# A change to a kernel

A Trainium2 kernel in raw Bass for eight cores. Each change is traced through the code before it is run; then its result is given, and at the end why.

## The inputs

From the reference program:

~~~python
D_MODEL = 1024
BATCH = 8
SEQ = 4096
DEPTH = 1
CHUNK = 64
D_MIX = D_MODEL
HEAD_DIM = 64
SGU_HEADS = 8
SGU_WIDTH = SGU_HEADS * HEAD_DIM
SGU_BLOCK = 128
FOX_HEADS = 8
FOX_WIDTH = FOX_HEADS * HEAD_DIM
Q_BLOCK = 128
D_FF = 2816
EPS = 1e-6
N_OUT_GROUPS = SGU_HEADS + FOX_HEADS
SPLITS = (SGU_WIDTH, 2 * SGU_WIDTH, 2 * SGU_WIDTH + FOX_WIDTH,
          2 * SGU_WIDTH + 2 * FOX_WIDTH, 2 * SGU_WIDTH + 3 * FOX_WIDTH)
IN_COLS = 2 * SGU_WIDTH + 3 * FOX_WIDTH + FOX_HEADS
def setup_inputs(seed: int = 0) -> dict:
    key = jax.random.key(seed)
    ks = jax.random.split(key, 24)
    n = lambda k, shape, s: jax.random.normal(k, shape, jnp.float32) * s
    L = DEPTH
    return {
        "x": jax.random.normal(ks[0], (BATCH, SEQ, D_MODEL), jnp.float32),
        "ffn1_norm_g": 1.0 + n(ks[1], (L, D_MODEL), 0.02),
        "ffn1_w1": n(ks[2], (L, D_MODEL, D_FF), D_MODEL ** -0.5),
        "ffn1_w3": n(ks[3], (L, D_MODEL, D_FF), D_MODEL ** -0.5),
        "ffn1_w2": n(ks[4], (L, D_FF, D_MODEL), D_FF ** -0.5),
        "mix_norm_g": 1.0 + n(ks[5], (L, D_MODEL), 0.02),
        "w_in": n(ks[6], (L, D_MODEL, IN_COLS), D_MODEL ** -0.5),
        "fox_f_bias": 2.0 + n(ks[7], (L, FOX_HEADS), 0.1),
        "sgu_ln_g": 1.0 + n(ks[8], (L, SGU_WIDTH), 0.02),
        "sgu_ln_b": n(ks[9], (L, SGU_WIDTH), 0.02),
        "sgu_w_s": n(ks[10], (L, SGU_HEADS, SGU_BLOCK, SGU_BLOCK), SGU_BLOCK ** -0.5),
        "sgu_b_s": 1.0 + n(ks[11], (L, SGU_HEADS, SGU_BLOCK), 0.1),
        "mix_out_g": 1.0 + n(ks[12], (L, D_MIX), 0.02),
        "w_out": n(ks[13], (L, D_MIX, D_MODEL), D_MIX ** -0.5),
        "ffn2_norm_g": 1.0 + n(ks[14], (L, D_MODEL), 0.02),
        "ffn2_w1": n(ks[15], (L, D_MODEL, D_FF), D_MODEL ** -0.5),
        "ffn2_w3": n(ks[16], (L, D_MODEL, D_FF), D_MODEL ** -0.5),
        "ffn2_w2": n(ks[17], (L, D_FF, D_MODEL), D_FF ** -0.5),
        "final_norm_g": 1.0 + n(ks[18], (D_MODEL,), 0.02),
    }
~~~

## The kernel

This version passes the check below. Parts that the changes do not touch are left out, as marked.

~~~python
import numpy as np
from contextlib import ExitStack
import concourse.bass as bass
import concourse.mybir as mybir
from concourse.bass_utils import run_bass_kernel_spmd
F32 = mybir.dt.float32
BF16 = mybir.dt.bfloat16
AF = mybir.ActivationFunctionType
ALU = mybir.AluOpType
AX = mybir.AxisListType
D = 1024
DFF = 2816
NFF = 22
# ... lines 14 to 21 stand in the diff
    def __init__(self, nc):
        def sem(name):
            return nc.alloc_semaphore("F_s_" + name)
        self.cst, self.ident = sem("cst"), sem("ident")
        self.wg, self.w2 = [sem("wg0"), sem("wg1")], sem("w2")
        self.xin = [sem("xin0"), sem("xin1")]
        self.xr = [sem("xr%d" % i) for i in range(NX)]
        self.st = [sem("st%d" % i) for i in range(NX)]
        self.sq, self.std, self.rstd, self.hbf = sem("sq"), sem("std"), sem("rstd"), sem("hbf")
        self.tp, self.hT = sem("tp"), sem("hT")
        self.pa, self.pb, self.sil, self.aT = sem("pa"), sem("pb"), sem("sil"), sem("aT")
        self.py, self.xadd = sem("py"), sem("xadd")
        self.sq2, self.std2, self.rstd2, self.fin = sem("sq2"), sem("std2"), sem("rstd2"), sem("fin")
def ffn_phase(nc, F, S, src, dst, gd, w1d, w3d, w2d, identd, epsd, fgd, ph):
    NT = S // 512
    NSUB = S // 128
# ... lines 38 to 41 left out
    with ExitStack() as es:
        def sb(name, shape, dt):
            return es.enter_context(nc.sbuf_tensor("%s_%s" % (ph, name), shape, dt))
        def ps(name, shape, dt):
            return es.enter_context(nc.psum_tensor("%s_%s" % (ph, name), shape, dt))
# ... lines 47 to 49 left out
        xin = [sb("xin%d" % i, [128, D], F32) for i in range(2)]
        hbf = [sb("hbf%d" % i, [128, D], BF16) for i in range(2)]
        ssq = sb("ssq", [128, NSUB], F32)
        std = sb("std", [128, NSUB], F32)
        rstd = sb("rstd", [128, NSUB], F32)
        hT = sb("hT", [128, 8, 512], BF16)
        ident = sb("ident", [128, 128], BF16)
        gfm = sb("gfm", [128, 8], F32)
        eps = sb("eps", [128, 1], F32)
# ... lines 59 to 67 left out
        tp = [ps("tp%d" % i, [128, 8, 128], BF16) for i in range(2)]
        pa = [ps("pa%d" % i, [128, 512], F32) for i in range(2)]
        pb = [ps("pb%d" % i, [128, 512], F32) for i in range(2)]
        py = [ps("py%d" % i, [128, 512], F32) for i in range(2)]
        s_cst, s_ident, s_wg, s_w2 = F.cst, F.ident, F.wg, F.w2
        s_xin, s_xr, s_st = F.xin, F.xr, F.st
        s_sq, s_std, s_rstd, s_hbf, s_tp, s_hT = F.sq, F.std, F.rstd, F.hbf, F.tp, F.hT
# ... lines 75 to 77 left out
        def sp_prog(e):
# ... lines 79 to 82 left out
            def load_x(g):
                if g >= 2:
                    e.wait_ge(s_hbf, g - 1)
                e.dma_start(out=xin[g % 2][:, :], in_=src[(g - g0) * 128:(g - g0 + 1) * 128, :]).then_inc(s_xin[g % 2], 16)
# ... lines 87 to 119 left out
        def pe_prog(e):
            def transposes(g):
                e.wait_ge(s_hbf, g + 1)
                if g >= 2:
                    e.wait_ge(s_hT, g - 1)
                for k in range(8):
                    ins = e.transpose(out=tp[g % 2][:, k, :], in_=hbf[g % 2][:, k * 128:(k + 1) * 128], identity=ident[:, :])
                ins.then_inc(s_tp, 1)
# ... lines 128 to 167 left out
            def norm(g):
                e.wait_ge(s_xin[g % 2], 16 * (g // 2 + 1))
                if g >= 2:
                    e.wait_ge(s_tp, g - 1)
                e.activation(out=hbf[g % 2][:, :], in_=xin[g % 2][:, :], func=AF.Square,
                             accum_out=ssq[:, g - g0:g - g0 + 1]).then_inc(s_sq, 1)
                e.wait_ge(s_sq, g + 1)
                e.activation(out=std[:, g - g0:g - g0 + 1], in_=ssq[:, g - g0:g - g0 + 1], func=AF.Sqrt, scale=1.0 / D,
                             bias=eps[:, 0:1]).then_inc(s_std, 1)
# ... lines 177 to 203 left out
        def dve_prog(e):
            def norm(g):
                e.wait_ge(s_std, g + 1)
                e.reciprocal(out=rstd[:, g - g0:g - g0 + 1], in_=std[:, g - g0:g - g0 + 1]).then_inc(s_rstd, 1)
                e.wait_ge(s_rstd, g + 1)
                e.tensor_scalar(out=hbf[g % 2][:, :], in0=xin[g % 2][:, :], scalar1=rstd[:, g - g0:g - g0 + 1], scalar2=None,
                                op0=ALU.mult).then_inc(s_hbf, 1)
            def evac(g):
                s = g % 4
                e.wait_ge(s_tp, g + 1)
                e.tensor_tensor(out=hT[:, :, s * 128:(s + 1) * 128], in0=tp[g % 2][:, :, :],
                                in1=gfm[:, :].unsqueeze(2).to_broadcast([128, 8, 128]), op=ALU.mult).then_inc(s_hT, 1)
# ... lines 216 to 257 left out
def b0_phase(nc, dr, Wo, wsT, B2c):
    with ExitStack() as es:
        def sb(name, shape, dt):
            return es.enter_context(nc.sbuf_tensor("B0_" + name, shape, dt))
        def sem(name):
            return nc.alloc_semaphore("B0_s_" + name)
# ... lines 264 to 267 left out
        lnb = sb("lnb", [128, 8, 64], F32)
# ... lines 269 to 271 left out
        prs = es.enter_context(nc.psum_tensor("B0_prs", [128, 8], F32))
        s_ld, s_wo, s_ws, s_prs, s_rs, s_b2 = sem("ld"), sem("wo"), sem("ws"), sem("prs"), sem("rs"), sem("b2")
        def sp_prog(e):
# ... lines 275 to 278 left out
            e.dma_start(out=lnb[:, :, :], in_=dr["lnb"].rearrange("p (h c) -> p h c", c=64)).then_inc(s_ld, 16)
            e.dma_start(out=bsT[:, :], in_=dr["bsT"]).then_inc(s_ld, 16)
            e.wait_ge(s_ld, 96)
        def dve_prog(e):
            e.wait_ge(s_ld, 96)
            for kc in range(8):
                e.tensor_scalar(out=Wo[:, kc, :], in0=wost[:, kc, :], scalar1=ogfm[:, kc:kc + 1], scalar2=None,
                                op0=ALU.mult).then_inc(s_wo, 1)
            e.memset(onesb[:, :], 1.0).then_inc(s_ws, 1)
            e.tensor_tensor(out=wsT[:, :, :], in0=wsf[:, :, :], in1=smk[:, :].unsqueeze(1).to_broadcast([128, 8, 128]),
                            op=ALU.mult).then_inc(s_ws, 1)
# ... lines 290 to 292 left out
            e.tensor_tensor(out=B2c[:, :, :], in0=lnb[:, :, :], in1=rs[:, :].unsqueeze(2).to_broadcast([128, 8, 64]),
                            op=ALU.mult).then_inc(s_b2, 1)
            e.wait_ge(s_b2, 1)
            e.tensor_tensor(out=B2c[:, :, :], in0=B2c[:, :, :], in1=bsT[:, :].unsqueeze(2).to_broadcast([128, 8, 64]),
                            op=ALU.add).then_inc(s_b2, 1)
            e.wait_ge(s_b2, 2)
            e.wait_ge(s_wo, 8)
        def pe_prog(e):
            e.wait_ge(s_ws, 2)
            for h in range(8):
                ins = mm(e, prs[:, h:h + 1], wsT[:, h, :], onesb[:, 0:1], True, True)
            ins.then_inc(s_prs, 1)
        with nc.Block() as block:
# ... lines 306 to 314 stand in the diff
        def ps(name, shape, dt):
            return es.enter_context(nc.psum_tensor("B1_" + name, shape, dt))
# ... lines 317 to 331 stand in the diff
        one8 = sb("one8", [8, 1], F32)
        qst = sb("qst", [128, 4, 512], BF16)
        kst = sb("kst", [128, 4, 512], BF16)
        vst = sb("vst", [128, 4, 4, 192], BF16)
        yst = sb("yst", [128, 4, 512], BF16)
        augq = sb("augq", [8, 6, 512], BF16)
        augk = sb("augk", [8, 6, 512], BF16)
# ... lines 339 to 408 stand in the diff
            e.wait_ge(s_kd, 128 * NCH)
            for q in (s_qa, s_ka, s_vd, s_yd):
# ... lines 411 to 420 stand in the diff
                if g >= 2:
                    e.wait_ge(s_hT, g - 1)
# ... lines 423 to 569 stand in the diff
                    ys = slice((y % 4) * 128, (y % 4 + 1) * 128)
# ... lines 571 to 611 stand in the diff
                        e.wait_ge(s_ka, 16 * c)
# ... lines 613 to 688 stand in the diff
            block.vector(dve_prog)
            block.gpsimd(pool_prog)
            block.sync(sp_prog)
def wpart_slots(NCH):
    at, tail = {}, {}
    for c in range(NCH):
        left = 32 if c > 0 else 0
        nxt = 0
        for h in range(8):
# ... lines 698 to 707 left out
def b2_phase(nc, S, x1, x2, qTd, kTd, vd, ysTd, dr, Wo):
    NCH = S // 512
    NSUB = S // 128
    NV = NSUB // 8
    NU = 8 * NCH
    with ExitStack() as es:
        def sb(name, shape, dt):
            return es.enter_context(nc.sbuf_tensor("B2_" + name, shape, dt))
        def ps(name, shape, dt):
            return es.enter_context(nc.psum_tensor("B2_" + name, shape, dt))
        def sem(name):
            return nc.alloc_semaphore("B2_s_" + name)
# ... lines 720 to 726 left out
        X = [sb("X%d" % i, [128, 512], BF16) for i in range(2)]
# ... lines 728 to 737 left out
        s_cst, s_zq, s_zk = sem("cst"), sem("zq"), sem("zk")
# ... lines 739 to 743 left out
        s_S, s_P, s_PV, s_O = sem("S"), sem("P"), sem("PV"), sem("O")
# ... lines 745 to 893 left out
        def dve_prog(e):
# ... lines 895 to 917 left out
            for u in range(NU):
# ... lines 919 to 932 left out
                e.tensor_tensor(out=X[u % 2][:, :], in0=Ocp[u % 2][:, :], in1=Ocp[u % 2][:, :], op=ALU.mult).then_inc(s_X, 1)
# ... lines 934 to 942 left out
def build_nc(S=4096):
    nc = bass.Bass("TRN2", target_bir_lowering=False)
    NSUB = S // 128
# ... lines 946 to 951 left out
    f1w1 = din("f1w1", [128, 8, DFF])
    f1w3 = din("f1w3", [128, 8, DFF])
    f1w2 = din("f1w2", [128, NFF, D])
    f2g = din("f2g", [128, 8])
    f2w1 = din("f2w1", [128, 8, DFF])
    f2w3 = din("f2w3", [128, 8, DFF])
    f2w2 = din("f2w2", [128, NFF, D])
    fg = din("fg", [128, D])
# ... lines 960 to 966 stand in the diff
    out = nc.dram_tensor("out", [S, D], F32, kind="ExternalOutput").ap()
    x1 = dint("x1s", [S, D], F32)
    x2 = dint("x2s", [S, D], F32)
    qTd = dint("qTd", [8, 70, S], BF16)
    kTd = dint("kTd", [8, 70, S], BF16)
    vd = dint("vd", [NSUB, 128, 768], BF16)
    ysTd = dint("ysTd", [512, S], BF16)
    F = FfnSems(nc)
    ffn_phase(nc, F, S, x, x1, f1g, f1w1, f1w3, f1w2, ident, epsd, None, "A")
    with ExitStack() as es:
        Wo = es.enter_context(nc.sbuf_tensor("Wo", [128, 8, D], BF16))
        wsT = es.enter_context(nc.sbuf_tensor("wsT", [128, 8, 128], BF16))
        B2c = es.enter_context(nc.sbuf_tensor("B2c", [128, 8, 64], F32))
# ... lines 980 to 984 left out
def fm(v, n):
    return np.ascontiguousarray(np.asarray(v, np.float32).reshape(n, 128).T)
def wl(w, n):
    w = np.asarray(w, np.float32)
    return np.ascontiguousarray(w.reshape(n, 128, w.shape[1]).transpose(1, 0, 2))
def make_inmaps(inp, S, ncores):
# ... lines 991 to 995 left out
    b2b = np.zeros((128, 128), np.float32)
    b2b[64:, 64:] = 1.0 / 64
    b2b[:64, 64:] = EPS / 64
    shared = {
        "f1g": fm(g("ffn1_norm_g")[0], 8), "f1w1": wl(g("ffn1_w1")[0], 8), "f1w3": wl(g("ffn1_w3")[0], 8),
        "f1w2": wl(g("ffn1_w2")[0], NFF),
        "f2g": fm(g("ffn2_norm_g")[0], 8), "f2w1": wl(g("ffn2_w1")[0], 8), "f2w3": wl(g("ffn2_w3")[0], 8),
        "f2w2": wl(g("ffn2_w2")[0], NFF),
# ... lines 1004 to 1010 stand in the diff
        "ws": np.ascontiguousarray(g("sgu_w_s")[0].transpose(2, 0, 1)),
        "bsT": np.ascontiguousarray(g("sgu_b_s")[0].T),
        "og": fm(g("mix_out_g")[0], 8), "wo": wl(g("w_out")[0], 8),
        "nmask": -30000.0 * (pi[:, None] > pi[None, :]).astype(np.float32),
        "smask": ((pi[None, :] // 64) >= (pi[:, None] // 64)).astype(np.float32),
        "b2a": b2a, "b2b": b2b,
    }
    xs = g("x")
# ... lines 1019 to 1025 left out
def kernel(**inputs):
    S = 4096
# ... lines 1028 to 1035 left out
~~~

## The check

Each version is built for the chip and then run in the instruction-level simulator with its race detector on. The run must end, and the outputs must be finite and agree with the reference within bounds. A version can fail by a data race, a semaphore race, a deadlock, NaN or inf, wrong values, a read of memory that it has not written, or a refusal by the build. The simulator fills memory that was never written with NaN and refuses most reads of bytes that still belong to an earlier tile.

## Change 1, to the kernel above

~~~diff
--- before.py
+++ after.py
@@ -14,8 +14,6 @@
 NX = 3
 EPS = 1e-6
 INC = 2568
-GC1 = 0.044715
-GC2 = 1.5957691216057308
 def mm(e, out, lhsT, rhs, first, last):
     return e.matmul(out, lhsT=lhsT, rhs=rhs, start=first, stop=last)
 class FfnSems:
@@ -306,9 +304,14 @@
             block.tensor(pe_prog)
             block.vector(dve_prog)
             block.sync(sp_prog)
+NSLOT = 21
+def sub_at(T, off, NCH):
+    c, r = divmod(T - off, NSLOT)
+    return 4 * c + r // 2 if 0 <= c < NCH and r in (0, 2, 4, 6) else None
 def b1_phase(nc, S, src, qTd, kTd, vd, ysTd, dr, wsT, B2c):
     NCH = S // 512
     NSUB = S // 128
+    TEND = NSLOT * NCH + 12
     with ExitStack() as es:
         def sb(name, shape, dt):
             return es.enter_context(nc.sbuf_tensor("B1_" + name, shape, dt))
@@ -317,15 +320,16 @@
         def sem(name):
             return nc.alloc_semaphore("B1_s_" + name)
         Win = sb("Win", [128, 8, INC], BF16)
-        xin = [sb("xin%d" % i, [128, D], F32) for i in range(2)]
+        xin = [sb("xin%d" % i, [128, D], F32) for i in range(4)]
         hbf = [sb("hbf%d" % i, [128, D], BF16) for i in range(2)]
+        sqj = sb("sqj", [128, D], BF16)
         ssq = sb("ssq", [128, NSUB], F32)
-        std = sb("std", [128, NSUB], F32)
+        ms = sb("ms", [128, NSUB], F32)
         rstd = sb("rstd", [128, NSUB], F32)
+        mhalf = sb("mhalf", [128, 8], F32)
         hT2 = [sb("hT%d" % i, [128, 8, 512], BF16) for i in range(2)]
         ident = sb("ident", [128, 128], BF16)
-        gfm = sb("gfm", [128, 8], F32)
-        eps = sb("eps", [128, 1], F32)
+        gbc = sb("gbc", [128, D], F32)
         lng = sb("lng", [128, 512], F32)
         fb = sb("fb", [8, 1], F32)
         nfb = sb("nfb", [8, 1], F32)
@@ -339,70 +343,77 @@
         ef = sb("ef", [8, 512], F32)
         lf = sb("lf", [8, 512], F32)
         Fc = [sb("Fc%d" % i, [8, 512], F32) for i in range(2)]
-        tmpU = [sb("tmpU%d" % i, [128, 512], F32) for i in range(3)]
-        tmpV = [sb("tmpV%d" % i, [128, 512], F32) for i in range(3)]
-        gu = [sb("gu%d" % i, [128, 512], F32) for i in range(3)]
-        gv = [sb("gv%d" % i, [128, 512], F32) for i in range(3)]
-        nbf = [sb("nbf%d" % i, [128, 8, 64], BF16) for i in range(3)]
+        gu = [sb("gu%d" % i, [128, 512], F32) for i in range(4)]
+        gv = [sb("gv%d" % i, [128, 512], F32) for i in range(2)]
+        t1 = [sb("t1%d" % i, [128, 512], F32) for i in range(2)]
+        nbf = [sb("nbf%d" % i, [128, 8, 64], BF16) for i in range(2)]
+        yb = [sb("yb%d" % i, [128, 512], F32) for i in range(2)]
+        yy = [sb("yy%d" % i, [128, 512], F32) for i in range(3)]
+        ysq = [sb("ysq%d" % i, [128, 512], F32) for i in range(2)]
         yn = [sb("yn%d" % i, [128, 512], BF16) for i in range(2)]
-        vsum, vssq, mu, m2, var, sdv, rstdv, nmr = [sb(n, [128, NSUB], F32) for n in
-                                                    ("vsum", "vssq", "mu", "m2", "var", "sdv", "rstdv", "nmr")]
+        bst = sb("bst", [128, 6], F32)
+        mv = sb("mv", [128, NSUB, 2], F32)
+        lv = sb("lv", [128, NSUB], F32)
+        lr = sb("lr", [128, NSUB], F32)
         gss = sb("gss", [128, NSUB, 8], F32)
-        gsd = sb("gsd", [128, NSUB, 8], F32)
+        gm = sb("gm", [128, NSUB, 8], F32)
         gr = sb("gr", [128, NSUB, 8], F32)
         tp = [ps("tp%d" % i, [128, 8, 128], BF16) for i in range(2)]
-        pA = [ps("pA%d" % i, [128, 512], F32) for i in range(2)]
-        pB = [ps("pB%d" % i, [128, 512], F32) for i in range(2)]
+        pP = [ps("pP%d" % i, [128, 512], F32) for i in range(4)]
         pM = ps("pM", [128, 8, 64], F32)
         pT = ps("pT", [128, 4, 128], BF16)
-        s_cst, s_ident, s_win, s_init = sem("cst"), sem("ident"), sem("win"), sem("init")
-        s_xin = [sem("xin0"), sem("xin1")]
-        s_sq, s_std, s_rstd, s_hbf, s_tp, s_hT = sem("sq"), sem("std"), sem("rstd"), sem("hbf"), sem("tp"), sem("hT")
-        s_qk, s_q, s_k = sem("qk"), sem("q"), sem("k")
+        s_cst, s_ident, s_init = sem("cst"), sem("ident"), sem("init")
+        s_win = [sem("win%d" % i) for i in range(4)]
+        s_xin = [sem("xin%d" % i) for i in range(4)]
+        s_sq, s_ms, s_rstd, s_hbf, s_tp, s_hT = sem("sq"), sem("ms"), sem("rstd"), sem("hbf"), sem("tp"), sem("hT")
+        s_grp, s_ev, s_k = sem("grp"), sem("ev"), sem("k")
         s_qd, s_kd, s_qa, s_ka, s_vd, s_yd = sem("qd"), sem("kd"), sem("qa"), sem("ka"), sem("vd"), sem("yd")
-        s_f, s_ef, s_lf, s_F, s_Fx, s_aug = sem("f"), sem("ef"), sem("lf"), sem("F"), sem("Fx"), sem("aug")
-        s_pv, s_v = sem("pv"), sem("v")
-        s_pu, s_pvv = sem("pu"), sem("pvv")
-        s_tU, s_tV, s_cU, s_cV, s_sU, s_sV = sem("tU"), sem("tV"), sem("cU"), sem("cV"), sem("sU"), sem("sV")
-        s_gu, s_gv = sem("gu"), sem("gv")
-        s_vssq, s_mu, s_m2, s_var, s_sdv, s_rv, s_nmr, s_nbf = [sem(n) for n in
-                                                               ("vssq", "mu", "m2", "var", "sdv", "rv", "nmr", "nbf")]
-        s_mix, s_y1, s_y2, s_y3, s_y4, s_gss, s_gsd, s_gr, s_yn = [sem(n) for n in
-                                                                   ("mix", "y1", "y2", "y3", "y4", "gss", "gsd", "gr", "yn")]
+        s_lf, s_F, s_Fx, s_aug = sem("lf"), sem("F"), sem("Fx"), sem("aug")
+        s_bst, s_mv, s_t1, s_lv, s_lr, s_nbf = [sem(n) for n in ("bst", "mv", "t1", "lv", "lr", "nbf")]
+        s_mix, s_yb, s_yy, s_ysq, s_gss, s_gm, s_gr, s_yn = [sem(n) for n in
+                                                            ("mix", "yb", "yy", "ysq", "gss", "gm", "gr", "yn")]
         s_yT, s_yst = sem("yT"), sem("yst")
         def v3(t):
             return t[:, :].rearrange("p (h c) -> p h c", c=64)
+        def ev_upto(c, i):
+            return 17 * c + (i + 1 if i < 4 else i - 3)
         def sp_prog(e):
-            for t, d in ((gfm, dr["mg"]), (eps, dr["epsc"]), (lng, dr["lng"]), (fb, dr["fb"])):
-                e.dma_start(out=t[:, :], in_=d).then_inc(s_cst, 16)
+            e.dma_start(out=gbc[:, :], in_=dr["mgb"]).then_inc(s_cst, 16)
+            e.dma_start(out=lng[:, :], in_=dr["lng"]).then_inc(s_cst, 16)
+            e.dma_start(out=fb[:, :], in_=dr["fb"]).then_inc(s_cst, 16)
             def load_x(g):
-                if g >= 2:
-                    e.wait_ge(s_hbf, g - 1)
-                e.dma_start(out=xin[g % 2][:, :], in_=src[g * 128:(g + 1) * 128, :]).then_inc(s_xin[g % 2], 16)
+                if g >= 4:
+                    e.wait_ge(s_hbf, g - 3)
+                e.dma_start(out=xin[g % 4][:, :], in_=src[g * 128:(g + 1) * 128, :]).then_inc(s_xin[g % 4], 16)
             for g in range(4):
                 load_x(g)
-            for t in range(NSUB + 3):
-                c, s = divmod(t, 4)
-                if t < NSUB:
-                    if s == 0:
-                        cs = slice(c * 512, (c + 1) * 512)
-                        e.wait_ge(s_q, 4 * c + 4)
-                        e.wait_ge(s_k, 4 * c + 4)
-                        for h in range(8):
-                            r0 = (h % 2) * 64
-                            e.dma_start(out=qTd[h, 0:64, cs], in_=qst[r0:r0 + 64, h // 2, :]).then_inc(s_qd, 16)
-                            e.dma_start(out=kTd[h, 0:64, cs], in_=kst[r0:r0 + 64, h // 2, :]).then_inc(s_kd, 16)
-                        e.wait_ge(s_v, 8 * c + 8)
-                        e.dma_start(out=vd[c * 4:(c + 1) * 4].rearrange("j p f -> p j f"),
-                                    in_=vst[:, :, :, :].rearrange("p s j f -> p s (j f)")).then_inc(s_vd, 16)
-                        e.wait_ge(s_aug, 4 * c + 4)
-                        e.dma_start(out=qTd[:, 64:70, cs], in_=augq[:, :, :]).then_inc(s_qa, 16)
-                        e.dma_start(out=kTd[:, 64:70, cs], in_=augk[:, :, :]).then_inc(s_ka, 16)
-                    if c + 1 < NCH:
-                        load_x(t + 4)
-                if t >= 3 and (t - 3) % 4 == 3:
-                    cy = (t - 3) // 4
-                    e.wait_ge(s_yst, 4 * cy + 4)
+            for T in range(TEND):
+                c, i = divmod(T, NSLOT)
+                cs = slice(c * 512, (c + 1) * 512)
+                if c + 1 < NCH and i in (1, 2, 3, 4):
+                    load_x(4 * c + 3 + i)
+                if c < NCH and i == 5:
+                    e.wait_ge(s_ev, ev_upto(c, 3))
+                    for h in range(8):
+                        r0 = (h % 2) * 64
+                        e.dma_start(out=qTd[h, 0:64, cs], in_=qst[r0:r0 + 64, h // 2, :]).then_inc(s_qd, 16)
+                if c < NCH and i == 9:
+                    e.wait_ge(s_k, 4 * c + 4)
+                    for h in range(8):
+                        r0 = (h % 2) * 64
+                        e.dma_start(out=kTd[h, 0:64, cs], in_=kst[r0:r0 + 64, h // 2, :]).then_inc(s_kd, 16)
+                if c < NCH and i == 13:
+                    e.wait_ge(s_ev, ev_upto(c, 12))
+                    e.dma_start(out=vd[c * 4:(c + 1) * 4].rearrange("j p f -> p j f"),
+                                in_=vst[:, :, :, :].rearrange("p s j f -> p s (j f)")).then_inc(s_vd, 16)
+                if c < NCH and i == 15:
+                    e.wait_ge(s_aug, 4 * c + 4)
+                    e.dma_start(out=qTd[:, 64:70, cs], in_=augq[:, :, :]).then_inc(s_qa, 16)
+                    e.dma_start(out=kTd[:, 64:70, cs], in_=augk[:, :, :]).then_inc(s_ka, 16)
+                y = sub_at(T, 25, NCH)
+                if y is not None and y % 4 == 3:
+                    cy = y // 4
+                    e.wait_ge(s_yst, y + 1)
                     e.dma_start(out=ysTd.rearrange("(kc p) n -> p kc n", p=128)[:, :, cy * 512:(cy + 1) * 512],
                                 in_=yst[:, :, :]).then_inc(s_yd, 16)
             e.wait_ge(s_qd, 128 * NCH)
@@ -411,10 +422,38 @@
                 e.wait_ge(q, 16 * NCH)
         def pool_prog(e):
             e.dma_start(out=ident[:, :], in_=dr["ident"]).then_inc(s_ident, 16)
-            for k in range(8):
-                for p in range(2):
-                    cs = slice(p * 1284, (p + 1) * 1284)
-                    e.dma_start(out=Win[:, k, cs], in_=dr["win"][:, k, cs]).then_inc(s_win, 16)
+            for n, (a, b) in enumerate(((1024, 1536), (1536, 2048), (2048, 2568), (0, 1024))):
+                e.dma_start(out=Win[:, :, a:b], in_=dr["win"][:, :, a:b]).then_inc(s_win[n], 16)
+            e.memset(mhalf[:, :], -0.5).then_inc(s_init, 1)
+            e.wait_ge(s_init, 7)
+            def norm(g):
+                gc = slice(g, g + 1)
+                e.wait_ge(s_sq, g + 1)
+                e.tensor_scalar(out=ms[:, gc], in0=ssq[:, gc], scalar1=1.0 / D, scalar2=EPS, op0=ALU.mult,
+                                op1=ALU.add).then_inc(s_ms, 1)
+                e.wait_ge(s_ms, g + 1)
+                e.tensor_tensor(out=rstd[:, gc], in0=ms[:, gc], in1=mhalf[:, 0:1], op=ALU.pow).then_inc(s_rstd, 1)
+            for g in range(4):
+                norm(g)
+            for T in range(TEND):
+                c, i = divmod(T, NSLOT)
+                y = sub_at(T, 21, NCH)
+                if y is not None:
+                    e.wait_ge(s_gss, y + 1)
+                    e.tensor_scalar(out=gm[:, y, :], in0=gss[:, y, :], scalar1=1.0 / 64, scalar2=EPS, op0=ALU.mult,
+                                    op1=ALU.add).then_inc(s_gm, 1)
+                    e.wait_ge(s_gm, y + 1)
+                    e.tensor_tensor(out=gr[:, y, :], in0=gm[:, y, :], in1=mhalf[:, :], op=ALU.pow).then_inc(s_gr, 1)
+                if c + 1 < NCH and i in (4, 6, 8, 10):
+                    norm(4 * c + 4 + (i - 4) // 2)
+                y = sub_at(T, 15, NCH)
+                if y is not None:
+                    yc = slice(y, y + 1)
+                    e.wait_ge(s_mv, y + 1)
+                    e.tensor_scalar(out=lv[:, yc], in0=mv[:, y, 1:2], scalar1=EPS, scalar2=1.0, op0=ALU.add,
+                                    op1=ALU.mult).then_inc(s_lv, 1)
+                    e.wait_ge(s_lv, y + 1)
+                    e.tensor_tensor(out=lr[:, yc], in0=lv[:, yc], in1=mhalf[:, 0:1], op=ALU.pow).then_inc(s_lr, 1)
         def pe_prog(e):
             def transposes(g):
                 e.wait_ge(s_hbf, g + 1)
@@ -423,147 +462,112 @@
                 for k in range(8):
                     ins = e.transpose(out=tp[g % 2][:, k, :], in_=hbf[g % 2][:, k * 128:(k + 1) * 128], identity=ident[:, :])
                 ins.then_inc(s_tp, 1)
+            def group(c, i):
+                G = NSLOT * c + i
+                hT, bank = hT2[c % 2], pP[G % 4]
+                if G >= 4:
+                    cp, ip = divmod(G - 4, NSLOT)
+                    if 4 <= ip < 8:
+                        e.wait_ge(s_k, 4 * cp + ip - 3)
+                    else:
+                        e.wait_ge(s_ev, ev_upto(cp, ip))
+                if i == 0:
+                    e.wait_ge(s_hT, 4 * c + 4)
+                if c == 0 and i in (0, 4, 8, 13):
+                    e.wait_ge(s_win[{0: 0, 4: 1, 8: 2, 13: 3}[i]], 16)
+                for k in range(8):
+                    if i < 8:
+                        ins = mm(e, bank[:, :], Win[:, k, 1024 + i * 128:1152 + i * 128], hT[:, k, :], k == 0, k == 7)
+                    elif i == 8:
+                        ins = mm(e, bank[0:8, :], Win[:, k, 2560:2568], hT[:, k, :], k == 0, k == 7)
+                    elif i < 13:
+                        ss = slice((i - 9) * 128, (i - 8) * 128)
+                        ins = mm(e, bank[:, :], hT[:, k, ss], Win[:, k, 2048:2560], k == 0, k == 7)
+                    else:
+                        s, uv = divmod(i - 13, 2)
+                        ss = slice(s * 128, (s + 1) * 128)
+                        ins = mm(e, bank[:, :], hT[:, k, ss], Win[:, k, uv * 512:(uv + 1) * 512], k == 0, k == 7)
+                ins.then_inc(s_grp, 1)
             e.wait_ge(s_ident, 16)
             for g in range(4):
                 transposes(g)
-            for t in range(NSUB + 3):
-                c, s = divmod(t, 4)
-                if t < NSUB and s == 0:
-                    hT = hT2[c % 2]
-                    e.wait_ge(s_hT, 4 * c + 4)
-                    if c == 0:
-                        e.wait_ge(s_win, 256)
-                    for j in range(8):
-                        if j >= 2 or c > 0:
-                            if j == 0:
-                                e.wait_ge(s_ef, c)
-                                e.wait_ge(s_k, 4 * c - 1)
-                            elif j == 1:
-                                e.wait_ge(s_k, 4 * c)
-                            elif j < 6:
-                                e.wait_ge(s_q, 4 * c + j - 1)
-                            else:
-                                e.wait_ge(s_k, 4 * c + j - 5)
-                        for k in range(8):
-                            ins = mm(e, pB[j % 2][:, :], Win[:, k, 1024 + j * 128:1152 + j * 128], hT[:, k, :], k == 0, k == 7)
-                        ins.then_inc(s_qk, 1)
-                    e.wait_ge(s_k, 4 * c + 3)
-                    for k in range(8):
-                        ins = mm(e, pB[0][0:8, :], Win[:, k, 2560:2568], hT[:, k, :], k == 0, k == 7)
-                    ins.then_inc(s_f, 1)
-                    for j in range(4):
-                        if j >= 2:
-                            e.wait_ge(s_v, 8 * c + 2 * (j - 1))
-                        elif c > 0 and j == 0:
-                            e.wait_ge(s_gu, t)
-                        elif c > 0:
-                            e.wait_ge(s_gv, t)
-                        for k in range(8):
-                            ins = mm(e, pA[j % 2][:, :], hT[:, k, j * 128:(j + 1) * 128], Win[:, k, 2048:2560], k == 0, k == 7)
-                        ins.then_inc(s_pv, 1)
-                if 0 <= t - 2 < NSUB:
-                    y = t - 2
+            for T in range(TEND):
+                c, i = divmod(T, NSLOT)
+                if c < NCH:
+                    group(c, i)
+                if c + 1 < NCH and i in (8, 10, 12, 14):
+                    transposes(4 * c + 4 + (i - 8) // 2)
+                y = sub_at(T, 18, NCH)
+                if y is not None:
                     e.wait_ge(s_nbf, y + 1)
                     if y >= 1:
-                        e.wait_ge(s_y1, y)
+                        e.wait_ge(s_yb, y)
                     for h in range(8):
-                        ins = mm(e, pM[:, h, :], wsT[:, h, :], nbf[y % 3][:, h, :], True, True)
+                        ins = mm(e, pM[:, h, :], wsT[:, h, :], nbf[y % 2][:, h, :], True, True)
                     ins.then_inc(s_mix, 1)
-                if t < NSUB:
-                    hT = hT2[c % 2]
-                    if s == 0:
-                        e.wait_ge(s_v, 8 * c + 6)
-                    else:
-                        e.wait_ge(s_gu, t)
-                    for k in range(8):
-                        ins = mm(e, pA[0][:, :], hT[:, k, s * 128:(s + 1) * 128], Win[:, k, 0:512], k == 0, k == 7)
-                    ins.then_inc(s_pu, 1)
-                    if s == 0:
-                        e.wait_ge(s_v, 8 * c + 8)
-                    else:
-                        e.wait_ge(s_gv, t)
-                    for k in range(8):
-                        ins = mm(e, pA[1][:, :], hT[:, k, s * 128:(s + 1) * 128], Win[:, k, 512:1024], k == 0, k == 7)
-                    ins.then_inc(s_pvv, 1)
-                if 0 <= t - 3 < NSUB:
-                    y = t - 3
+                y = sub_at(T, 24, NCH)
+                if y is not None:
                     e.wait_ge(s_yn, y + 1)
                     if y >= 1:
                         e.wait_ge(s_yst, y)
                     for kc in range(4):
                         ins = e.transpose(out=pT[:, kc, :], in_=yn[y % 2][:, kc * 128:(kc + 1) * 128], identity=ident[:, :])
                     ins.then_inc(s_yT, 1)
-                if t < NSUB and c + 1 < NCH:
-                    transposes(t + 4)
         def act_prog(e):
             def norm(g):
-                e.wait_ge(s_xin[g % 2], 16 * (g // 2 + 1))
-                if g >= 2:
-                    e.wait_ge(s_tp, g - 1)
-                e.activation(out=hbf[g % 2][:, :], in_=xin[g % 2][:, :], func=AF.Square,
-                             accum_out=ssq[:, g:g + 1]).then_inc(s_sq, 1)
-                e.wait_ge(s_sq, g + 1)
-                e.activation(out=std[:, g:g + 1], in_=ssq[:, g:g + 1], func=AF.Sqrt, scale=1.0 / D,
-                             bias=eps[:, 0:1]).then_inc(s_std, 1)
-            e.wait_ge(s_cst, 64)
-            e.wait_ge(s_init, 6)
+                e.wait_ge(s_xin[g % 4], 16 * (g // 4 + 1))
+                if g >= 1:
+                    e.wait_ge(s_sq, g)
+                e.activation(out=sqj[:, :], in_=xin[g % 4][:, :], func=AF.Square, accum_out=ssq[:, g:g + 1]).then_inc(s_sq, 1)
+            def evac(c, i):
+                G = NSLOT * c + i
+                bank = pP[G % 4]
+                if i == 0 and c > 0:
+                    e.wait_ge(s_qd, 128 * c)
+                if i == 8 and c > 0:
+                    e.wait_ge(s_Fx, 2 * c)
+                if i == 9 and c > 0:
+                    e.wait_ge(s_vd, 16 * c)
+                e.wait_ge(s_grp, G + 1)
+                if i < 4:
+                    e.activation(out=qst[:, i, :], in_=bank[:, :], func=AF.Copy, scale=0.125).then_inc(s_ev, 1)
+                elif i == 8:
+                    e.activation(out=ef[:, :], in_=bank[0:8, :], func=AF.Exp, scale=-1.0, bias=nfb[:, 0:1]).then_inc(s_ev, 1)
+                    e.wait_ge(s_ev, ev_upto(c, 8))
+                    e.activation(out=lf[:, :], in_=ef[:, :], func=AF.Ln, bias=one8[:, 0:1]).then_inc(s_lf, 1)
+                elif i < 13:
+                    pv4 = bank[:, :].rearrange("p (j hh d) -> p j hh d", hh=2, d=64)
+                    e.activation(out=vst[:, i - 9, :, 0:64], in_=pv4[:, :, 0, :], func=AF.Copy)
+                    e.activation(out=vst[:, i - 9, :, 128:192], in_=pv4[:, :, 1, :], func=AF.Copy).then_inc(s_ev, 1)
+                else:
+                    s, uv = divmod(i - 13, 2)
+                    g = 4 * c + s
+                    if uv == 0:
+                        if g >= 4:
+                            e.wait_ge(s_yy, g - 3)
+                        e.activation(out=gu[g % 4][:, :], in_=bank[:, :], func=AF.Gelu_apprx_tanh).then_inc(s_ev, 1)
+                    else:
+                        if g >= 2:
+                            e.wait_ge(s_t1, g - 1)
+                        e.activation(out=gv[g % 2][:, :], in_=bank[:, :], func=AF.Gelu_apprx_tanh).then_inc(s_ev, 1)
+            e.wait_ge(s_cst, 48)
+            e.wait_ge(s_init, 7)
             for g in range(4):
                 norm(g)
-            for t in range(NSUB + 3):
-                c, s = divmod(t, 4)
-                if t < NSUB and s == 0:
-                    if c > 0:
-                        e.wait_ge(s_qd, 128 * c)
-                    for j in range(4):
-                        e.wait_ge(s_qk, 8 * c + j + 1)
-                        e.activation(out=qst[:, j, :], in_=pB[j % 2][:, :], func=AF.Copy, scale=0.125).then_inc(s_q, 1)
-                    e.wait_ge(s_f, c + 1)
-                    if c > 0:
-                        e.wait_ge(s_Fx, 2 * c)
-                    e.activation(out=ef[:, :], in_=pB[0][0:8, :], func=AF.Exp, scale=-1.0, bias=nfb[:, 0:1]).then_inc(s_ef, 1)
-                    e.wait_ge(s_ef, c + 1)
-                    e.activation(out=lf[:, :], in_=ef[:, :], func=AF.Ln, bias=one8[:, 0:1]).then_inc(s_lf, 1)
-                    if c > 0:
-                        e.wait_ge(s_vd, 16 * c)
-                    for j in range(4):
-                        e.wait_ge(s_pv, 4 * c + j + 1)
-                        pv4 = pA[j % 2][:, :].rearrange("p (j hh d) -> p j hh d", hh=2, d=64)
-                        e.activation(out=vst[:, j, :, 0:64], in_=pv4[:, :, 0, :], func=AF.Copy).then_inc(s_v, 1)
-                        e.activation(out=vst[:, j, :, 128:192], in_=pv4[:, :, 1, :], func=AF.Copy).then_inc(s_v, 1)
-                if t < NSUB and c + 1 < NCH:
-                    norm(t + 4)
-                if 0 <= t - 1 < NSUB:
-                    y = t - 1
-                    w, yc = y % 3, slice(y, y + 1)
-                    e.wait_ge(s_gv, y + 1)
-                    e.activation(out=tmpV[w][:, :], in_=gv[w][:, :], func=AF.Square,
-                                 accum_out=vssq[:, yc]).then_inc(s_vssq, 1)
-                    e.wait_ge(s_var, y + 1)
-                    e.activation(out=sdv[:, yc], in_=var[:, yc], func=AF.Sqrt, bias=eps[:, 0:1]).then_inc(s_sdv, 1)
-                    if y >= 3:
-                        e.wait_ge(s_mix, y - 2)
-                    e.wait_ge(s_nmr, y + 1)
-                    e.activation(out=nbf[w][:, :, :], in_=v3(gv[w]), func=AF.Identity, scale=rstdv[:, yc],
-                                 bias=nmr[:, yc]).then_inc(s_nbf, 1)
-                if 0 <= t - 2 < NSUB:
-                    y = t - 2
-                    e.wait_ge(s_gss, y + 1)
-                    e.activation(out=gsd[:, y, :], in_=gss[:, y, :], func=AF.Sqrt, scale=1.0 / 64,
-                                 bias=eps[:, 0:1]).then_inc(s_gsd, 1)
-                if t < NSUB:
-                    w = t % 3
-                    e.wait_ge(s_pu, t + 1)
-                    if t >= 3:
-                        e.wait_ge(s_yn, t - 2)
-                    e.activation(out=tmpU[w][:, :], in_=pA[0][:, :], func=AF.Square, scale=float(np.sqrt(GC1))).then_inc(s_tU, 1)
-                    e.wait_ge(s_pvv, t + 1)
-                    e.activation(out=tmpV[w][:, :], in_=pA[1][:, :], func=AF.Square, scale=float(np.sqrt(GC1))).then_inc(s_tV, 1)
-                    e.wait_ge(s_cU, t + 1)
-                    e.activation(out=tmpU[w][:, :], in_=tmpU[w][:, :], func=AF.Sigmoid, scale=GC2).then_inc(s_sU, 1)
-                    e.wait_ge(s_cV, t + 1)
-                    e.activation(out=tmpV[w][:, :], in_=tmpV[w][:, :], func=AF.Sigmoid, scale=GC2).then_inc(s_sV, 1)
-                if 0 <= t - 3 < NSUB:
-                    y = t - 3
+            for T in range(TEND):
+                c, i = divmod(T, NSLOT)
+                if c < NCH and not 4 <= i < 8:
+                    evac(c, i)
+                if c + 1 < NCH and i in (4, 6, 8, 10):
+                    norm(4 * c + 4 + (i - 4) // 2)
+                y = sub_at(T, 20, NCH)
+                if y is not None:
+                    e.wait_ge(s_yy, y + 1)
+                    if y >= 2:
+                        e.wait_ge(s_gss, y - 1)
+                    e.activation(out=ysq[y % 2][:, :], in_=yy[y % 3][:, :], func=AF.Square).then_inc(s_ysq, 1)
+                y = sub_at(T, 25, NCH)
+                if y is not None:
                     e.wait_ge(s_yT, y + 1)
                     if y % 4 == 0 and y > 0:
                         e.wait_ge(s_yd, 16 * (y // 4))
@@ -571,41 +575,71 @@
                     e.activation(out=yst[:, :, ys], in_=pT[:, :, :], func=AF.Copy).then_inc(s_yst, 1)
         def dve_prog(e):
             def norm(g):
-                e.wait_ge(s_std, g + 1)
-                e.reciprocal(out=rstd[:, g:g + 1], in_=std[:, g:g + 1]).then_inc(s_rstd, 1)
                 e.wait_ge(s_rstd, g + 1)
-                e.tensor_scalar(out=hbf[g % 2][:, :], in0=xin[g % 2][:, :], scalar1=rstd[:, g:g + 1], scalar2=None,
-                                op0=ALU.mult).then_inc(s_hbf, 1)
+                if g >= 2:
+                    e.wait_ge(s_tp, g - 1)
+                e.scalar_tensor_tensor(out=hbf[g % 2][:, :], in0=xin[g % 4][:, :], scalar=rstd[:, g:g + 1], in1=gbc[:, :],
+                                       op0=ALU.mult, op1=ALU.mult).then_inc(s_hbf, 1)
             def evac(g):
                 s = g % 4
                 e.wait_ge(s_tp, g + 1)
-                e.tensor_tensor(out=hT2[(g // 4) % 2][:, :, s * 128:(s + 1) * 128], in0=tp[g % 2][:, :, :],
-                                in1=gfm[:, :].unsqueeze(2).to_broadcast([128, 8, 128]), op=ALU.mult).then_inc(s_hT, 1)
+                e.tensor_copy(out=hT2[(g // 4) % 2][:, :, s * 128:(s + 1) * 128], in_=tp[g % 2][:, :, :]).then_inc(s_hT, 1)
             e.memset(vst[:, :, :, :], 1.0).then_inc(s_init, 1)
             e.memset(augq[:, :, :], 1.0).then_inc(s_init, 1)
             e.memset(augk[:, :, :], 1.0).then_inc(s_init, 1)
             e.memset(Fc[1][:, :], 0.0).then_inc(s_init, 1)
             e.memset(one8[:, :], 1.0).then_inc(s_init, 1)
-            e.wait_ge(s_cst, 64)
+            e.wait_ge(s_cst, 48)
             e.tensor_scalar(out=nfb[:, :], in0=fb[:, :], scalar1=-1.0, scalar2=None, op0=ALU.mult).then_inc(s_init, 1)
-            e.wait_ge(s_init, 6)
+            e.wait_ge(s_init, 7)
             for g in range(4):
                 norm(g)
                 evac(g)
-            for t in range(NSUB + 3):
-                c, s = divmod(t, 4)
-                if t < NSUB and s == 0:
-                    if c > 0:
+            for T in range(TEND):
+                c, i = divmod(T, NSLOT)
+                if c < NCH and 4 <= i < 8:
+                    if i == 4 and c > 0:
                         e.wait_ge(s_kd, 128 * c)
-                    for j in range(4, 8):
-                        e.wait_ge(s_qk, 8 * c + j + 1)
-                        e.tensor_copy(out=kst[:, j - 4, :], in_=pB[j % 2][:, :]).then_inc(s_k, 1)
+                    e.wait_ge(s_grp, T + 1)
+                    e.tensor_copy(out=kst[:, i - 4, :], in_=pP[T % 4][:, :]).then_inc(s_k, 1)
+                y = sub_at(T, 17, NCH)
+                if y is not None:
+                    e.wait_ge(s_lr, y + 1)
+                    e.wait_ge(s_t1, y + 1)
+                    if y >= 2:
+                        e.wait_ge(s_mix, y - 1)
+                    e.tensor_scalar(out=nbf[y % 2][:, :, :], in0=v3(t1[y % 2]), scalar1=lr[:, y:y + 1], scalar2=None,
+                                    op0=ALU.mult).then_inc(s_nbf, 1)
+                y = sub_at(T, 19, NCH)
+                if y is not None:
+                    e.wait_ge(s_mix, y + 1)
+                    e.tensor_tensor(out=v3(yb[y % 2]), in0=pM[:, :, :], in1=B2c[:, :, :], op=ALU.add).then_inc(s_yb, 1)
+                    e.wait_ge(s_yb, y + 1)
+                    e.tensor_tensor(out=yy[y % 3][:, :], in0=yb[y % 2][:, :], in1=gu[y % 4][:, :], op=ALU.mult).then_inc(s_yy, 1)
+                y = sub_at(T, 21, NCH)
+                if y is not None:
+                    e.wait_ge(s_ysq, y + 1)
+                    e.tensor_reduce(out=gss[:, y, :], in_=v3(ysq[y % 2]), axis=AX.X, op=ALU.add).then_inc(s_gss, 1)
+                y = sub_at(T, 23, NCH)
+                if y is not None:
+                    e.wait_ge(s_gr, y + 1)
+                    if y >= 2:
+                        e.wait_ge(s_yT, y - 1)
+                    e.tensor_tensor(out=v3(yn[y % 2]), in0=v3(yy[y % 3]), in1=gr[:, y, :].unsqueeze(2).to_broadcast([128, 8, 64]),
+                                    op=ALU.mult).then_inc(s_yn, 1)
+                if c + 1 < NCH and i in (7, 9, 11, 13):
+                    norm(4 * c + 4 + (i - 7) // 2)
+                if c + 1 < NCH and i in (9, 11, 13, 15):
+                    evac(4 * c + 4 + (i - 9) // 2)
+                if c < NCH and i == 10:
                     fcc, fpp = Fc[c % 2], Fc[1 - c % 2]
                     e.wait_ge(s_lf, c + 1)
                     if c > 0:
                         e.wait_ge(s_F, c)
                     e.tensor_tensor_scan(out=fcc[:, :], data0=one8[:, 0:1].to_broadcast([8, 512]), data1=lf[:, :],
                                          initial=fpp[:, 511:512], op0=ALU.mult, op1=ALU.subtract).then_inc(s_F, 1)
+                if c < NCH and i == 11:
+                    fcc = Fc[c % 2]
                     e.wait_ge(s_F, c + 1)
                     if c > 0:
                         e.wait_ge(s_qa, 16 * c)
@@ -613,76 +647,27 @@
                     e.tensor_copy(out=augq[:, 0, :], in_=fcc[:, :]).then_inc(s_aug, 1)
                     e.wait_ge(s_aug, 4 * c + 1)
                     e.tensor_tensor(out=ef[:, :], in0=fcc[:, :], in1=augq[:, 0, :], op=ALU.subtract).then_inc(s_Fx, 1)
+                if c < NCH and i == 12:
                     e.wait_ge(s_Fx, 2 * c + 1)
                     e.tensor_copy(out=augq[:, 1, :], in_=ef[:, :]).then_inc(s_aug, 1)
                     e.wait_ge(s_aug, 4 * c + 2)
                     e.tensor_tensor(out=lf[:, :], in0=ef[:, :], in1=augq[:, 1, :], op=ALU.subtract).then_inc(s_Fx, 1)
+                if c < NCH and i == 14:
                     e.wait_ge(s_Fx, 2 * c + 2)
                     e.tensor_copy(out=augq[:, 2, :], in_=lf[:, :]).then_inc(s_aug, 1)
                     e.wait_ge(s_aug, 4 * c + 3)
                     e.tensor_scalar(out=augk[:, 3:6, :], in0=augq[:, 0:3, :], scalar1=-1.0, scalar2=None,
                                     op0=ALU.mult).then_inc(s_aug, 1)
-                if t < NSUB and c + 1 < NCH:
-                    norm(t + 4)
-                if 0 <= t - 1 < NSUB:
-                    y = t - 1
-                    yc = slice(y, y + 1)
-                    e.tensor_scalar(out=mu[:, yc], in0=vsum[:, yc], scalar1=1.0 / 512, scalar2=None,
-                                    op0=ALU.mult).then_inc(s_mu, 1)
-                    e.wait_ge(s_mu, y + 1)
-                    e.tensor_tensor(out=m2[:, yc], in0=mu[:, yc], in1=mu[:, yc], op=ALU.mult).then_inc(s_m2, 1)
-                    e.wait_ge(s_m2, y + 1)
-                    e.wait_ge(s_vssq, y + 1)
-                    e.scalar_tensor_tensor(out=var[:, yc], in0=vssq[:, yc], scalar=1.0 / 512, in1=m2[:, yc],
-                                           op0=ALU.mult, op1=ALU.subtract).then_inc(s_var, 1)
-                    e.wait_ge(s_sdv, y + 1)
-                    e.reciprocal(out=rstdv[:, yc], in_=sdv[:, yc]).then_inc(s_rv, 1)
-                    e.wait_ge(s_rv, y + 1)
-                    e.scalar_tensor_tensor(out=nmr[:, yc], in0=mu[:, yc], scalar=-1.0, in1=rstdv[:, yc],
-                                           op0=ALU.mult, op1=ALU.mult).then_inc(s_nmr, 1)
-                if 0 <= t - 2 < NSUB:
-                    y = t - 2
-                    w = y % 3
-                    e.wait_ge(s_mix, y + 1)
-                    e.tensor_tensor(out=v3(tmpU[w]), in0=pM[:, :, :], in1=v3(lng), op=ALU.mult).then_inc(s_y1, 1)
-                    e.wait_ge(s_y1, y + 1)
-                    e.tensor_tensor(out=v3(tmpU[w]), in0=v3(tmpU[w]), in1=B2c[:, :, :], op=ALU.add).then_inc(s_y2, 1)
-                    e.wait_ge(s_y2, y + 1)
-                    e.tensor_tensor(out=tmpU[w][:, :], in0=tmpU[w][:, :], in1=gu[w][:, :], op=ALU.mult).then_inc(s_y3, 1)
-                    e.wait_ge(s_y3, y + 1)
-                    e.tensor_tensor(out=tmpV[w][:, :], in0=tmpU[w][:, :], in1=tmpU[w][:, :], op=ALU.mult).then_inc(s_y4, 1)
-                    e.wait_ge(s_y4, y + 1)
-                    e.tensor_reduce(out=gss[:, y, :], in_=v3(tmpV[w]), axis=AX.X, op=ALU.add).then_inc(s_gss, 1)
-                if t < NSUB:
-                    w = t % 3
-                    e.wait_ge(s_tU, t + 1)
-                    e.scalar_tensor_tensor(out=tmpU[w][:, :], in0=tmpU[w][:, :], scalar=1.0, in1=pA[0][:, :],
-                                           op0=ALU.add, op1=ALU.mult).then_inc(s_cU, 1)
-                    e.wait_ge(s_tV, t + 1)
-                    e.scalar_tensor_tensor(out=tmpV[w][:, :], in0=tmpV[w][:, :], scalar=1.0, in1=pA[1][:, :],
-                                           op0=ALU.add, op1=ALU.mult).then_inc(s_cV, 1)
-                if 0 <= t - 2 < NSUB:
-                    y = t - 2
-                    w = y % 3
-                    e.wait_ge(s_gsd, y + 1)
-                    e.reciprocal(out=gr[:, y, :], in_=gsd[:, y, :]).then_inc(s_gr, 1)
-                    e.wait_ge(s_gr, y + 1)
-                    if y >= 2:
-                        e.wait_ge(s_yT, y - 1)
-                    e.tensor_tensor(out=v3(yn[y % 2]), in0=v3(tmpU[w]), in1=gr[:, y, :].unsqueeze(2).to_broadcast([128, 8, 64]),
-                                    op=ALU.mult).then_inc(s_yn, 1)
-                if t < NSUB:
-                    w, gc = t % 3, slice(t, t + 1)
-                    e.wait_ge(s_sU, t + 1)
-                    e.tensor_tensor(out=gu[w][:, :], in0=pA[0][:, :], in1=tmpU[w][:, :], op=ALU.mult).then_inc(s_gu, 1)
-                    e.wait_ge(s_sV, t + 1)
-                    if t >= 3:
-                        e.wait_ge(s_nbf, t - 2)
-                    e.scalar_tensor_tensor(out=gv[w][:, :], in0=pA[1][:, :], scalar=1.0, in1=tmpV[w][:, :],
-                                           op0=ALU.mult, op1=ALU.mult, accum_out=vsum[:, gc]).then_inc(s_gv, 1)
-                    e.wait_ge(s_gv, t + 1)
-                if t < NSUB and c + 1 < NCH:
-                    evac(t + 4)
+                y = sub_at(T, 15, NCH)
+                if y is not None:
+                    cy, sy = divmod(y, 4)
+                    e.wait_ge(s_ev, ev_upto(cy, 14 + 2 * sy))
+                    e.bn_stats(out=bst[:, :], in_=gv[y % 2][:, :]).then_inc(s_bst, 1)
+                    e.wait_ge(s_bst, y + 1)
+                    e.bn_aggr(out=mv[:, y, :], in_=bst[:, :]).then_inc(s_mv, 1)
+                    e.wait_ge(s_mv, y + 1)
+                    e.scalar_tensor_tensor(out=t1[y % 2][:, :], in0=gv[y % 2][:, :], scalar=mv[:, y, 0:1], in1=lng[:, :],
+                                           op0=ALU.subtract, op1=ALU.mult).then_inc(s_t1, 1)
         with nc.Block() as block:
             block.tensor(pe_prog)
             block.scalar(act_prog)
@@ -960,7 +945,7 @@
     ident = din("ident", [128, 128])
     epsd = din("epsc", [128, 1])
     dr = {"ident": ident, "epsc": epsd}
-    for nm, shp in (("mg", [128, 8]), ("win", [128, 8, INC]), ("fb", [8, 1]), ("lng", [128, 512]), ("lnb", [128, 512]),
+    for nm, shp in (("mgb", [128, D]), ("win", [128, 8, INC]), ("fb", [8, 1]), ("lng", [128, 512]), ("lnb", [128, 512]),
                     ("ws", [128, 8, 128]), ("bsT", [128, 8]), ("og", [128, 8]), ("wo", [128, 8, D]),
                     ("nmask", [128, 128]), ("smask", [128, 128]), ("b2a", [128, 128]), ("b2b", [128, 128])):
         dr[nm] = din(nm, shp)
@@ -1004,7 +989,7 @@
         "fg": np.ascontiguousarray(np.broadcast_to(g("final_norm_g")[None, :], (128, D))),
         "ident": np.eye(128, dtype=np.float32),
         "epsc": np.full((128, 1), EPS, np.float32),
-        "mg": fm(g("mix_norm_g")[0], 8), "win": wl(g("w_in")[0], 8),
+        "mgb": np.ascontiguousarray(np.broadcast_to(g("mix_norm_g")[0][None, :], (128, D))), "win": wl(g("w_in")[0], 8),
         "fb": np.ascontiguousarray(g("fox_f_bias")[0].reshape(8, 1)),
         "lng": np.ascontiguousarray(np.broadcast_to(g("sgu_ln_g")[0][None, :], (128, 512))),
         "lnb": np.ascontiguousarray(np.broadcast_to(g("sgu_ln_b")[0][None, :], (128, 512))),
~~~

### Trace

1. Hunks in order.
 - The GELU constants go; `NSLOT = 21`, `sub_at` and `TEND` arrive.
 - Buffers: four `xin`; new `sqj`, `ms`, `mhalf`, `gbc`, `t1`, `yb`, `yy`, `ysq`, `bst`, `mv`, `lv`, `lr`, `gm`; `tmpU`, `tmpV`, `gfm`, `eps`, `std` go.
 - PSUM: `pA` and `pB` become `pP[0..3]`.
 - Semaphores: new set with `s_grp`, `s_ev` and split `s_win`, `s_xin`.
 - SP: loads and stores keyed to slot T.
 - Pool: four Win DMAs, and the rsqrt work by `ALU.pow`.
 - PE: `group(c, i)`, transposes, mix, yT by slot.
 - ACT: Square, evacuations, `Gelu_apprx_tanh`.
 - DVE: new norm, bn_stats, mix tail, forget-gate chain spread over slots.
 - Host: `mg` [128,8] becomes `mgb` [128,D].

2. Space. The per-partition bytes of the old changed set are xin 8192 and tmp/gu/gv/nbf/yn 29696. The new set is xin 16384, sqj 2048, gbc 4096, and gu..yn 34816, so growth is about 19 KB. The large items sum as Win 41088, hT 16384, xin 16384, Wo/wsT/B2c 20480, staging and aug 30720, ef/lf/Fc 8192, gu..yn 34816, and the rest about 16.5 KB: roughly 185 KB against about 208 KiB. PSUM: tp 2, pP 4, pM 1, pT half a bank; eight banks at most. B1 semaphores fall from 58 to 46.

3. Evacuation counts. Per chunk ACT increments `s_ev` four times for q, once for i=8, four for v and eight for u/v, which is 17. `ev_upto(c, 8)` = 17c+5, `ev_upto(c, 12)` = 17c+9, `ev_upto(c, 20)` = 17c+17. All match. K slots use `s_k`: ip=4 gives 4cp+1, ip=7 gives 4cp+4. So `group` at G overwrites `pP[G % 4]` only after G-4 was read. At G=21 (c=1, i=0), G-4=17 waits `s_ev` 14: four q, one f, four v, then slots 13 to 17, which is 14.

4. Does one increment for two v copies leave the first copy unprotected? `e.activation(out=vst[:, i - 9, :, 0:64]...)` carries none; the second does. They write disjoint columns, and both read one bank. The Trainium skill (ScalarE page) says the stages are pipelined at one element per cycle, and the PSUM page calls the ScalarE queue strict FIFO. The second copy has the same size and enters the same pipe behind the first, so its completion comes after the first's. That ordering is an inference from the FIFO pipe, and is noted as a residual risk.

5. Win columns. i 0..3 read 1024..1535 (`s_win[0]`), 4..7 read 1536..2047, 8 reads 2560..2567, 9..12 read 2048..2559 (both in the third DMA), 13 onward reads 0..1023. The waits at c==0 name 0, 4, 8, 13, each before its first read. The fp32 to bf16 casts stay on Pool.

6. Norm path. `s_init` totals seven: six from DVE, one from Pool's `mhalf` memset; all waiters ask for seven. ACT squares into `sqj` behind `s_sq`; Pool waits `s_sq` g+1, `s_ms` g+1; DVE waits `s_rstd` g+1, which transitively covers `xin`. `hbf[g % 2]` reuse waits `s_tp` g-1, the transpose of g-2. The reload `s_hbf` g-3 means norm(g-4) ended, hence its square too. `gbc` is behind `s_cst` 48, three DMAs of 16.

7. hT reuse. `evac(8)` writes `hT2[0]`, which chunk 0 groups read. DVE waits `s_tp` 9; PE issues transposes(8) at T=29, after group 20 of chunk 0. Matmuls complete in program order by the TensorE page, so the reads are over.

8. Forget gate. ACT rewrites `lf` at slot 8 of chunk c after only `s_Fx` 2c. Could the copy of `lf` into `augq[:, 2, :]` at slot 14 of c-1 still be reading? ACT waits `s_grp` for slot 8; PE at i==0 waited `s_hT` 4c+4, from `evac` at DVE slot 15. Slot 14 already waits `s_aug` 4(c-1)+3, after that copy, so the read is finished. `ef` at slot 12 is covered by the same chain. `Fc` scans wait `s_F`.

9. SGU buffers, with y=s in a chunk.
 - `gu[g % 4]`: rewrite waits `s_yy` g-3, the product of g-4. DVE's read is covered by the earlier `s_ev` wait at offset 15.
 - `gv[g % 2]`: waits `s_t1` g-1. `bst` is rewritten only after the wait on `s_mv` y+1.
 - `t1[y % 2]`: nbf(y-2) sits at 13+2s, t1(y) at 15+2s on the same queue.
 - `nbf`: waits `s_mix` y-1. `pM`: PE waits `s_yb` y.
 - `yy[y % 3]`: before yy(3), DVE has waited `s_ysq` 1 at gss(0), and `s_yb` 4 on yb(3), which it issued after yn(0). yy(3) is at T=25, gss(0) at 21, yn(0) at 23.
 - `ysq`: waits `s_gss` y-1; `yn`: waits `s_yT` y-1; `pT`: waits `s_yst` y.

10. Deadlock. Dependencies at slot T point to T-1 or earlier, or run PE → ACT → DVE → Pool within T, or ACT → SP at offset 25. PE mix at 18+2s needs nbf from 17+2s; DVE yb at 19+2s needs that mix; ACT ysq at 20 needs 19; DVE gss at 21 needs 20; Pool at 21 needs gss, which precedes DVE's norms; yn at 23 needs Pool 21. PE transposes at 8, 10, 12, 14 need norms at 7, 9, 11, 13; norm(4c+6) at 11 needs the transpose from 8. Pool norm at 4 needs ACT's square at 4. First trips: norm(2) needs transposes(0), which needs only hbf 0 and `ident`. Last: y=31 at offset 25 is T=178, and TEND=180. No cycle appears.

11. DMA staging. qst rewrite waits `s_qd` 128c, kst `s_kd` 128c, vst `s_vd` 16c, yst `s_yd` at y=4 (T=46), whose store is at T=31.

12. Values. `hbf` = x·rstd·g, so the transposed copy needs no `gfm`. `t1` = (v−mean)·lng, then times (var+EPS)^-0.5; lng varies only over free columns, so applying it before the token mix equals applying it after. `gm` = sum/64+EPS, to power -0.5. The old formula x·sigmoid(1.5958(x+0.0447x³)) is tanh-GELU, which `Gelu_apprx_tanh` names.

13. Legality. Pool touches only SBUF. bn_stats takes 512 elements into [128,6]; bn_aggr writes mean and variance into `mv[:, y, :]`. The Trainium skill does not say whether Pool `tensor_tensor` accepts pow; it names a gelu_apprx_tanh table set. Nothing printed contradicts either.

14. Weighing. No reuse is found open and every count agrees. The riskiest new access is the `pP` rotation, closed by `e.wait_ge(s_ev, ev_upto(cp, ip))` and its `s_k` twin; the `lf` rewrite is closed by `s_hT`. Residual doubt lies with pow on Pool and the uncounted v copy. A pass is expected.

Verdict before the run: it passes the check (chance of passing: 77 in 100).

### Result

The version passed the check. It also gave the right result on a Trainium2 chip.

## Why change 1 passed

A near version failed with a data race:

~~~text
RaceCondition: Single-core race (core 0)
READ(B1_t10) without proper synchronization with prior op WRITE(B1_t10) which is DVE instruction #385, but this READ is only synchronized with DVE instructions through #384.
Prior Instruction I-10001 : DVE TensorScalarPtr out=[dt.float32@B1_t10_set:[[512, 128], [1, 512]]] in=[dt.float32@B1_gv0_set:[[512, 128], [1, 512]], dt.float32@B1_mv_set:[[64, 128], [1, 1]], dt.float32@B1_lng_set:[[512, 128], [1, 512]]] op0=AluOpType.subtract reverse0=False op1=AluOpType.mult reverse1=False apply_transpose=False is_tensor_scalar_addr=False is_scalar_tensor_tensor=True is_tensor_tensor_scan=False negate_second_output=False  update:S[B1_s_t1]++1
[cut]
~~~

From that version to this one:

~~~diff
--- before.py
+++ after.py
@@ -606,4 +606,5 @@
                 if y is not None:
                     e.wait_ge(s_lr, y + 1)
+                    e.wait_ge(s_t1, y + 1)
                     if y >= 2:
                         e.wait_ge(s_mix, y - 1)
~~~

The near version broke at `t1`: DVE writes it and DVE reads it back.

At offset 15 DVE issues `e.bn_aggr(...)` with `s_mv`, then the subtract-and-scale into `t1[y % 2]` with `s_t1`. At offset 17 it reads `v3(t1[y % 2])` into `nbf`. The wait `s_lr` does not cover that write: Pool computes `lr` after `e.wait_ge(s_mv, y + 1)`, so `s_lr` proves only that `bn_aggr` finished. For y=0 no printed DVE compute instruction stands between write and read: T=16 issues none, and `nbf` is the first at T=17.

The line that closes it is `e.wait_ge(s_t1, y + 1)`, the only line the near version lacks. Its message names the write of `B1_t10`, DVE #385, and says the read is ordered only through #384. Likely #384 is the `bn_aggr` reached through `s_lr`, and the reader the first `nbf`.

The deciding rule is the Trainium skill's VectorE page: the DRAIN does not make a same-engine read-after-write safe. The message agrees. The passing version also ran right on the chip; no chip run of the near version is shown.

The trace in hindsight. The forecast was right. Steps 3 and 9 carried it, by counting evacuations and reuse waits. Step 9 treats `t1` only as a rewrite: "nbf(y-2) sits at 13+2s, t1(y) at 15+2s on the same queue". It never takes up the read after write at offset 17, nor quotes its `s_t1` wait. The rewrite has more than queue order: `yb`(y-2), earlier in that same slot for s of 2 and 3 and in an earlier slot otherwise, waits `s_mix` y-1, which follows `nbf`(y-2). The step's slot 13+2s likewise holds only for s of 2 and 3; in later chunks, for s of 0 and 1, `nbf`(y-2) sits at slot 2s, which is earlier still, so its conclusion stands.

Step 4 rested on an inference about the ScalarE pipe, and step 13 on unknown legality of Pool `pow`. The pass settles that the build accepts `pow` there, and that the checker accepts the uncounted first `vst` copy.

To carry over. When a value goes from one VectorE instruction to a later one, check that a wait or an explicit drain before the reader covers that writer itself; a wait routed through another engine may prove only an earlier VectorE instruction finished.
